# A change to a kernel

A Trainium2 kernel in raw Bass. Each change is traced through the code before it is run; then its result is given, and at the end why.

## The inputs

From the reference program:

~~~python
D_MODEL = 2048
BATCH = 1
SEQ = 128
DEPTH = 1
DEC_BATCH = 1
DEC_SEQ = 256
PAST_LEN = 128
GRID_W = 64
D_MIX = D_MODEL
GLA_WIDTH = D_MIX // 2
GLA_HEADS = 4
GLA_DV = GLA_WIDTH // GLA_HEADS
GLA_DK = GLA_DV // 2
GLA_KDIM = GLA_HEADS * GLA_DK
GLA_RANK = 16
GLA_TAU = 16.0
GLA_CHUNK = 64
HY_WIDTH = D_MIX - GLA_WIDTH
HY_ORDER = 2
HY_SHORT = 3
HY_BANDS = 16
HY_PE_DIM = 1 + 2 * HY_BANDS
HY_FILTER_HIDDEN = 64
HY_TARGET = 1e-2
HY_FAST_PCT = 0.3
HY_SLOW_PCT = 1.5
N_GROUPS = 4
EXP_PER_GROUP = 4
N_EXPERTS = N_GROUPS * EXP_PER_GROUP
TOP_K_IN_GROUP = 2
D_EXPERT = D_MODEL // 4
N_IN_COLS = 2 * GLA_KDIM + 2 * GLA_WIDTH + 2 * GLA_RANK + (HY_ORDER + 1) * HY_WIDTH
EPS = 1e-6
kernel_name = 'hybrid_gla_hyena_hmoe_diffusion_step'
~~~

The reference program's inputs, by name, type and shape:

~~~text
x_prompt: float32 [1, 128, 2048]
x_sample: float32 [1, 256, 2048]
c: float32 [1, 2048]
state_gla_fwd: float32 [1, 1, 4, 128, 256]
state_gla_bwd: float32 [1, 1, 4, 128, 256]
c_ctx: float32 [2048]
w_ada: float32 [1, 2048, 12288]
b_ada: float32 [1, 12288]
g_pre_mix: float32 [1, 2048]
g_post_mix: float32 [1, 2048]
g_pre_ffn: float32 [1, 2048]
g_post_ffn: float32 [1, 2048]
w_in: float32 [1, 2048, 6176]
w_dec_f: float32 [1, 16, 512]
b_dec_f: float32 [1, 512]
w_dec_b: float32 [1, 16, 512]
b_dec_b: float32 [1, 512]
g_gla: float32 [1, 256]
hy_conv_w: float32 [1, 3, 3072]
hy_conv_b: float32 [1, 3072]
hy_w1: float32 [1, 33, 64]
hy_b1: float32 [1, 64]
hy_w2: float32 [1, 64, 64]
hy_b2: float32 [1, 64]
hy_w3: float32 [1, 64, 4096]
hy_freq: float32 [1, 64]
hy_bias: float32 [1, 2, 1024]
g_hy: float32 [1, 1024]
w_out: float32 [1, 2048, 2048]
w_router_grp: float32 [1, 2048, 4]
b_router_grp: float32 [1, 4]
w_router_exp: float32 [1, 2048, 16]
b_router_exp: float32 [1, 16]
w_exp_gate: float32 [1, 16, 2048, 512]
w_exp_up: float32 [1, 16, 2048, 512]
w_exp_down: float32 [1, 16, 512, 2048]
~~~

## The kernel

This version passes the check below. Parts that the changes do not touch are left out, as marked.

~~~python
import math
from contextlib import ExitStack
import numpy as np
import concourse.bass as bass
from concourse import mybir
F32 = mybir.dt.float32
I32 = mybir.dt.int32
ALU = mybir.AluOpType
ACT = mybir.ActivationFunctionType
AX = mybir.AxisListType
P = 128
D = 2048
KT = D // P
SEQ, DEC = 128, 256
NT = (SEQ + DEC) // P
TOK = NT * P
# ... lines 17 to 21 left out
HYW = 1024
HALF = HYW // 2
BANDS, HID = 16, 64
PE_DIM = 1 + 2 * BANDS
# ... lines 26 to 29 left out
NCOL = 512
COL_Q, COL_K, COL_V, COL_G = 0, 512, 1024, 2048
COL_LR, COL_HY = 3072, 3104
SLOT = 4096
RING = 3
BLK = 64
# ... lines 36 to 42 left out
TILES = [[0], [1, 2]]
# ... lines 44 to 49 stand in the diff
    sel = np.zeros((P, 2, P), np.float32)
# ... lines 51 to 67 left out
    even, odd = np.outer(i, w), np.outer(i + 0.5, w)
    ahead = [np.cos(even), np.sin(even), np.cos(odd), np.sin(odd)]
    back = [m.T / n for m, n in zip(ahead[:2] + ahead, (P, P, 2 * P, 2 * P, 2 * P, 2 * P))]
    dft = np.stack(ahead + back, 1)
    pe, decay = np.zeros((PE_DIM, TOK), np.float32), np.zeros((P, NT, HYW), np.float32)
    bands = np.linspace(1e-4, BANDS - 1, BANDS, dtype=np.float32).astype(np.float64)
    rate = np.abs(np.linspace(math.log(1e-2) / 1.5, math.log(1e-2) / 0.3, HYW, dtype=np.float32))
    for tiles in TILES:
# ... lines 76 to 87 left out
    def op(self, ins, sem=None):
        sem = self.step if sem is None else sem
        ins.then_inc(sem, 1)
        self.n[sem.name] = self.n.get(sem.name, 0) + 1
        self.last = (sem, self.n[sem.name])
    def sync(self):
        self.e.wait_ge(*self.last)
ARENA = 26624
MIX = 6144
AT_ARENA = RING * SLOT
AT_HT = AT_ARENA + ARENA
AT_MOD = AT_HT + KT * TOK
# ... lines 100 to 103 left out
def build(nc, T):
    ctx = ExitStack()
    with ctx:
        def sb(name, shape, dt=F32):
            return ctx.enter_context(nc.sbuf_tensor("s_" + name, shape, dt))
        sems = {}
        def S(name):
            if name not in sems:
                sems[name] = ctx.enter_context(nc.semaphore(name))
            return sems[name]
# ... lines 114 to 116 left out
        hT = mem[:, AT_HT:AT_MOD].rearrange("p (k t) -> p k t", k=KT)
# ... lines 118 to 121 left out
        ones = sb("ones", [P, P])
# ... lines 123 to 126 left out
        colB = sb("colB", [P, 96])
        hdn = sb("hdn", [P, TOK])
        stat = sb("stat", [P, 64])
# ... lines 130 to 135 left out
        ident, tri = base[:, 0:P], base[:, P:2 * P]
# ... lines 137 to 144 left out
        ps = ctx.enter_context(nc.psum_tensor("ps", [P, 8, NCOL], F32))
        def region(start, *shape, rows=P):
            n = int(np.prod(shape))
            assert start + n <= ARENA, (start, n)
            v = arena[0:rows, start:start + n]
            if len(shape) == 1:
                return v
            names = "abcde"[:len(shape)]
            sizes = dict(zip(names, shape))
            return v.rearrange(f"p ({' '.join(names)}) -> p {' '.join(names)}", **sizes)
        x_sb = region(2 * MIX, NT, D)
        y_sb = region(3 * MIX, NT, D)
        h_tm = region(0, NT, D)
        w1s = region(24576, HID, rows=PE_DIM)
        w2s = region(24640, 2 * HID, rows=HID)
        pe_sb = region(24768, TOK, rows=PE_DIM)
        ftmp = region(23552, 2, TOK)
        rowsA = region(25856, P, rows=50)
        rowsB = region(25984, P, rows=96)
        reset = region(26112, TOK)
        one_col = region(26496, 2, 32)
        wlr = region(21504, KT, 2 * RANK)
# ... lines 167 to 172 stand in the diff
        Pb = [region(MIX + 3072 * d, HEADS, TOK) for d in range(2)]
        Bb = [region(MIX + 1536 + 3072 * d, HEADS, TOK) for d in range(2)]
        ksT = [region(2 * MIX + 1536 * d, NT, HEADS * DK) for d in range(2)]
        vtm = region(2 * MIX + 3072, NT, HEADS * DV)
        gtm = region(3 * MIX, NT, HEADS * DV)
# ... lines 178 to 194 stand in the diff
            return v.rearrange(f"p ({' '.join(names)}) -> p {' '.join(names)}", **dict(zip(names, shape)))
        wr = at(AT_GAIN, KT, 32)
# ... lines 197 to 233 left out
        h_dram = nc.dram_tensor("h_rows", [TOK, D], F32).ap()
# ... lines 235 to 240 stand in the diff
        def nth_read(reader, key):
            names = used[uses[key][0]]
            return sum(reader in uses[k][1] for k in names[:uses[key][2]])
        def wait_read(eng, reader, key):
            eng.wait_ge(S(f"free_{reader}{uses[key][0]}"), nth_read(reader, key))
        def take(pe, bank, key, readers=("dve",)):
            assert key not in uses, key
            if used[bank]:
                for r in uses[used[bank][-1]][1]:
                    wait_read(pe, r, used[bank][-1])
            uses[key] = (bank, readers, len(used[bank]) + 1)
            used[bank].append(key)
        def filled(key):
            return S(f"full{uses[key][0]}")
        def read(eng, key):
            bank, _, nth = uses[key]
            eng.wait_ge(S(f"full{bank}"), nth)
            return bank
        def freed(reader, key):
            return S(f"free_{reader}{uses[key][0]}")
# ... lines 261 to 270 left out
        def slot_done(ins, key=None):
# ... lines 272 to 295 left out
        def piece_src(n):
            q, a, b = chunk_place(n // PIECES)
            rows = n % PIECES * 2 * P
            cols = q * D + 2 * a * NCOL
# ... lines 300 to 315 left out
        def _(pe):
            mm, tr = nc.tensor.matmul, nc.tensor.transpose
            pe.wait_ge(S("in_base"), 16)
# ... lines 319 to 330 stand in the diff
                take(pe, bank, key)
                pe.wait_ge(S("chunk_ready"), m + 1)
                for c in range(2):
                    for j in range(2):
                        r = 32 * (2 * a + j)
                        mi = mm(ps[r:r + 32, bank, b * 256:(b + 1) * 256], one_col[:, c, :],
                                chunk_sums(m)[:, c, j * 256:(j + 1) * 256], start=(c == 0), stop=(c == 1),
                                skip_group_check=True)
                mi.then_inc(filled(key), 1)
            ada_at = [0]
            def ada_step():
# ... lines 342 to 344 left out
                for n in range(8):
# ... lines 346 to 351 left out
                    if k == KT - 1 and n == 3:
                        m.then_inc(filled(key), 1)
                slot_done(m, key if k == KT - 1 else None)
# ... lines 355 to 373 stand in the diff
                    m = tr(ps[:, bank, m_ * P:(m_ + 1) * P], mod[:, q, m_ * P:(m_ + 1) * P], ident)
                m.then_inc(filled(f"modT{q}"), 1)
# ... lines 376 to 379 left out
            def project_half(key, kind, w, col0, kh, readers=("act",), between=None, banks=(0, 1, 2, 3),
                             head=iter(()), turn=iter(())):
                n = 4 if kind == "fm" else NT
                v = next_slot(pe, w_block(w, kh * 8 * P, col0))
                for m_ in range(n):
                    bk = f"{key}_{m_}"
                    if kh == 0:
                        take(pe, banks[m_], bk, readers)
                    if m_ == 2 and between:
                        between()
                    for k in range(8):
                        kk = kh * 8 + k
                        if key == "q" and m_ == 0:
                            pe.wait_ge(S("h_modulated"), kk + 1)
                        if kind == "fm":
                            m = mm(ps[:, banks[m_], 0:TOK], v[:, k, m_ * P:(m_ + 1) * P], hT[:, kk, :],
                                   start=(kk == 0), stop=(kk == KT - 1))
                        else:
                            m = mm(ps[:, banks[m_], :], hT[:, kk, m_ * P:(m_ + 1) * P], v[:, k, :],
                                   start=(kk == 0), stop=(kk == KT - 1))
                        if k == 7 and (m_ < n - 1 or kh == 0):
                            if kh == 1:
                                m.then_inc(filled(bk), 1)
                            if m_ == n - 1:
                                slot_done(m)
                        elif k == 7:
                            slot_done(m, bk)
                        if (m_ * 8 + k + 1) % n == 0:
                            next(head, None)
                    next(turn, None)
                if (key, kh) in ADA_SUMS:
                    ada_sum(ADA_SUMS[key, kh])
# ... lines 412 to 459 left out
            def gla_output(h, t):
# ... lines 461 to 470 left out
                for d, c in inter:
                    r = CHUNK * (c % 2)
                    m = mm(ps[r:r + CHUNK, o, 0:DV], Pb[d][:, h, c * CHUNK:(c + 1) * CHUNK],
                           Sst[:, d, STATE_IN[d][c], :], start=False, stop=(d, c) == inter[-1],
                           skip_group_check=True)
                m.then_inc(filled(f"o{h}{t}"), 1)
# ... lines 477 to 485 left out
            def hy_turn(hb, part, banks=(2, 3, 2), chunk=None):
                for t in range(NT):
                    if t == 0:
                        wait_read(pe, "dve", f"hy{hb}{part}_3")
# ... lines 490 to 494 left out
                    m.then_inc(filled(key), 1)
                    if t == NT - 1 and chunk is not None:
                        ada_sum(chunk)
                    yield
# ... lines 499 to 530 stand in the diff
                    wait_read(pe, "act", f"zx{ho // 2}0{NT - 1}")
                for t, table, row, bank in ((0, COS, 0, 3), (0, SIN, 1, 2), (1, COS, 2, 4), (2, COS_ODD, 3, 7),
                                            (1, SIN, 4, 5), (2, SIN_ODD, 5, 6)):
                    transform(zx[:, 0, t, :], table, f"Z{ho}{row}", bank, ("act",) if t == 2 else ("dve",))
            def conv_back(ho):
                for t in range(NT):
                    pe.wait_ge(S("Y_ready"), 6 * ho + 2 * t + 2)
# ... lines 538 to 541 left out
                    m.then_inc(filled(f"c{ho}{t}"), 1)
            project_half("g1", "tm", w_in, COL_G + NCOL, 0)
            project_half("g1", "tm", w_in, COL_G + NCOL, 1, head=gla_head(0))
            for hb, part, ho in HYENA_BLOCKS:
                where = (f"hy{hb}{part}", "fm", w_in, COL_HY + part * HYW + hb * HALF)
                both = ("act", "dve")
# ... lines 548 to 557 left out
                if ho == 0:
                    project_half(*where, 0, both, turn=hy_turn(0, 1, (7, 7, 7), 11))
                else:
# ... lines 561 to 569 stand in the diff
            def turn_y(g, banks):
                pe.wait_ge(*((S("ygla_ready"), NT * HEADS), (S("yhy_ready"), NT))[g])
                for kt in range(8):
# ... lines 573 to 579 left out
                    m.then_inc(filled(f"yT{g}{kt}"), 1)
# ... lines 581 to 681 left out
            pe.sem_inc(S("x_turns"), 1)
# ... lines 683 to 793 left out
        def _(sp):
# ... lines 795 to 843 left out
            for t in range(NT):
                if t == NT - 1:
                    sp.wait_ge(filled("h223"), uses["h223"][2])
                    load_weights(1, 2)
                wait_read(sp, "act", f"h2{t}3")
                sp.dma_start(h_dram[t * P:(t + 1) * P, :], h_tm[:, t, :]).then_inc(S("h_stored"), 16)
# ... lines 850 to 865 left out
            for half in range(2):
                c = slice(half * (D // 2), (half + 1) * (D // 2))
                sp.wait_ge(S("out_ready"), half + 3)
# ... lines 869 to 871 left out
        def _(pool):
            g = Engine(pool, S("pool_step"))
# ... lines 874 to 880 stand in the diff
            for c in range(2):
# ... lines 882 to 890 left out
            for i, name in enumerate(("g_pre_mix", "g_post_mix", "g_pre_ffn", "g_post_ffn")):
# ... lines 892 to 897 stand in the diff
            pool.wait_ge(S("wdec_zero"), 1)
            for j in range(4):
# ... lines 900 to 913 stand in the diff
                else:
                    wait_read(pool, "dve", f"o{h - 1}2")
                for d, name in enumerate(("state_gla_fwd", "state_gla_bwd")):
                    pool.dma_start(Sst[:, d, 2, :], T[name][0, 0, h]).then_inc(S("in_s0"), 16)
                wait_read(pool, "dve", f"upd{h}11")
                for d, name in enumerate(("new_fwd", "new_bwd")):
                    pool.dma_start(T[name][0, 0, h], Sst[:, d, 1, :]).then_inc(S("state_out"), 16)
            for i in range(3):
                rows = slice((NE - 1) * BLK + i * DEC, (NE - 1) * BLK + (i + 1) * DEC)
                pool.dma_start(y_dram[rows, :], T["x_sample"][0]).then_inc(S("y_filled"), 16)
            pool.wait_ge(S("in_base"), 16)
            pool.dma_start(y_dram[Y_ROWS:Y_ROWS + 1, :].rearrange("o (r n) -> (o r) n", r=8), base[2:10, 2 * P:4 * P]
# ... lines 926 to 944 stand in the diff
                               ).then_inc(S("gate_rows"), 16)
            wait_read(pool, "dve", "c32")
            for t in range(NT):
                pool.dma_start(x_sb[:, t, :], x_rows[t]).then_inc(S("in_x_again"), 16)
# ... lines 949 to 961 left out
            pool.dma_start(br[:, 0:NG], T["b_router_grp"].broadcast_to([P, NG])).then_inc(S("in_router"), 16)
            pool.dma_start(br[:, NG:NG + NE], T["b_router_exp"].broadcast_to([P, NE])).then_inc(S("in_router"), 16)
# ... lines 964 to 967 left out
            def fetch(b):
                pool.wait_ge(S("x_turns"), b * 2 + 1)
# ... lines 970 to 1002 left out
        def _(act):
            a = Engine(act, S("act_step"))
# ... lines 1005 to 1018 stand in the diff
            act.wait_ge(S("sT_zero"), 1)
            for c in range(2):
                a.op(A(sT[:, :, c], colA[:, 16 * c:16 * c + 16], ACT.Silu), S("sT_ready"))
            act.wait_ge(S("sin_arg"), 1)
            a.op(A(ftmp[0:HID, 1, :], ftmp[0:HID, 0, :], ACT.Sin), S("hid_ready"))
            def squares(src, junk, col):
                a.sync()
                a.op(A(junk, src, ACT.Square, accum_out=stat[:, col:col + 1]))
            def roots(col, n, width):
# ... lines 1028 to 1049 stand in the diff
            for d in range(2):
                for h in range(HEADS):
# ... lines 1052 to 1113 left out
                conv_middle(0, 1, m_)
# ... lines 1115 to 1136 stand in the diff
                    key = f"yT{g}{kt}"
                    b = read(act, key)
# ... lines 1139 to 1146 left out
            def h_columns2(t, groups=(0, 2)):
                for g in groups:
                    b = read(act, f"h2T{t}{g}")
                    for i in range(4):
                        kt = 4 * g + i
# ... lines 1152 to 1251 left out
            for n, t in enumerate(ORDER):
                for half in range(2):
                    act.wait_ge(S("rows_up"), 2 * n + half + 1)
# ... lines 1255 to 1264 left out
        def _(dve):
# ... lines 1266 to 1268 left out
            def inverse_roots(col, n):
                rms_n[0] += 1
                dve.wait_ge(S("rms"), rms_n[0])
                v.op(ve.reciprocal(stat[:, col:col + n], stat[:, col:col + n]))
                v.sync()
# ... lines 1274 to 1281 stand in the diff
                v.op(ve.tensor_scalar(u, ps[0:n_rows, b, 0:TOK], fcol[0:n_rows, bcol:bcol + 1], fcol[0:n_rows, 2:3],
                                      ALU.add, ALU.mult),
                     freed("dve", key))
                v.sync()
                v.op(ve.tensor_scalar(n, u, 1 / (2 * math.pi), MAGIC, ALU.mult, ALU.add))
                v.sync()
                v.op(ve.tensor_scalar(n, n, MAGIC, None, ALU.subtract))
                v.sync()
                v.op(ve.scalar_tensor_tensor(out=u, in0=n, scalar=-TWO_PI_HI, in1=u, op0=ALU.mult, op1=ALU.add))
                v.sync()
                v.op(ve.scalar_tensor_tensor(out=u, in0=n, scalar=-TWO_PI_LO, in1=u, op0=ALU.mult, op1=ALU.add))
                v.sync()
                v.op(ve.tensor_scalar(u, u, PI_SAFE, -PI_SAFE, ALU.min, ALU.max), S("sin_arg"))
            dve.wait_ge(S("in_mlp"), 16 * 9)
            sine_argument("hid1", 0, HID)
            def mod_chunk(m):
# ... lines 1298 to 1301 left out
                r, cols = slice(64 * a, 64 * a + 64), slice(256 * h, 256 * h + 256)
# ... lines 1303 to 1318 left out
            def ada_steps():
                for m in range(CHUNKS):
# ... lines 1321 to 1324 left out
                    for i in range(PIECES):
                        n = PIECES * m + i
                        dve.wait_ge(S(f"piece{n % 4}"), 32 * (n // 4 + 1))
                        for k in range(2):
# ... lines 1329 to 1338 left out
                            if i == PIECES - 1 and k == 1:
                                v.sync()
                                dve.sem_inc(S("chunk_ready"), 1)
                            yield
            ada = ada_steps()
# ... lines 1344 to 1353 stand in the diff
                b = read(dve, f"modT{q}")
# ... lines 1355 to 1360 left out
            wait_read(dve, "act", f"xT{KT - 1}")
            for kt in range(KT):
                for c, toks in ((0, slice(0, SEQ)), (1, slice(SEQ, TOK))):
                    v.op(ve.tensor_scalar(hT[:, kt, toks], hT[:, kt, toks], modT[:, 1, c, kt:kt + 1],
# ... lines 1365 to 1370 stand in the diff
                    wait_read(dve, "act", f"la{d}{h}")
# ... lines 1372 to 1374 left out
            dve.wait_ge(S("pool_const"), 1)
# ... lines 1376 to 1440 left out
            def meanwhile(h, event):
                if h == 2:
                    run(1)
                    if event % 2 == 1:
                        short_conv(0, 0, event // 2)
                else:
                    run((2, 1, 2, 1, 1, 1, 2, 2)[event])
# ... lines 1448 to 1456 left out
            def short_conv(hb, part, m_):
# ... lines 1458 to 1463 left out
                for tap, w in ((0, colB[:, c:c + 1]), (2, colB[:, 48 + c:49 + c])):
# ... lines 1465 to 1468 left out
                    v.op(ve.scalar_tensor_tensor(out=yw[:, :, to(CHUNK)], in0=uw[:, :, fr(CHUNK)], scalar=w,
                                                 in1=yw[:, :, to(CHUNK)], op0=ALU.mult, op1=ALU.add),
# ... lines 1471 to 1523 stand in the diff
                v.op(ve.tensor_tensor(Yb[:, 0, :], Yb[:, 0, :], temps[0], ALU.subtract), S("Y_ready"))
                v.op(ve.tensor_tensor(Yb[:, 1, :], Yb[:, 1, :], temps[1], ALU.add), S("Y_ready"))
# ... lines 1526 to 1532 left out
                products(Yb[:, 2, :], Yb[:, 3, :], 2, temps[0], temps[2], (temps[1], temps[3]))
# ... lines 1534 to 1540 stand in the diff
                for i, (plus, minus) in enumerate(((temps[0], temps[4]), (temps[2], temps[1]))):
                    v.op(ve.tensor_tensor(Yb[:, 2 + i, :], plus, minus, ALU.add), S("Y_ready"))
                for i, (plus, minus) in enumerate(((temps[0], temps[4]), (temps[2], temps[1]))):
                    v.op(ve.tensor_tensor(Yb[:, 4 + i, :], plus, minus, ALU.subtract), S("Y_ready"))
            def gate_conv(ho):
                if ho == 1:
                    dve.wait_ge(S("state_out"), 32 * HEADS)
                for t in range(NT):
                    b = read(dve, f"c{ho}{t}")
                    dst = zx[:, 0, t, :] if ho % 2 == 0 else z2[:, t, ho // 2, :]
# ... lines 1551 to 1576 left out
            for hb, part, ho in HYENA_BLOCKS[2:]:
                if ho > 0:
                    long_conv(ho - 1)
# ... lines 1580 to 1589 stand in the diff
            inverse_roots(20, NT)
# ... lines 1591 to 1595 left out
            def h_columns2(t, groups=(1, 3)):
                for g in groups:
                    b = read(dve, f"h2T{t}{g}")
                    for i in range(4):
                        kt = 4 * g + i
# ... lines 1601 to 1816 left out
    T = {name: nc.dram_tensor("in_" + name, a.shape, mybir.dt.from_np(a.dtype), kind="ExternalInput").ap()
         for name, a in arrays.items()}
    for name, shape in _OUTS:
        T[name] = nc.dram_tensor("out_" + name, shape, F32, kind="ExternalOutput").ap()
# ... lines 1821 to 1823 left out
~~~

## The check

Each version is built for the chip and then run in the instruction-level simulator with its race detector on. The run must end, and the outputs must be finite and agree with the reference within bounds. A version can fail by a data race, a semaphore race, a deadlock, NaN or inf, wrong values, a read of memory that it has not written, or a refusal by the build. The simulator fills memory that was never written with NaN and refuses most reads of bytes that still belong to an earlier tile. The race detector takes semaphore waits and drains, with what follows from them, as order. Queue order serves between TensorE's matmuls and transposes, except in the row-tile case below; on another engine it does not order a compute instruction's write after an earlier compute instruction's read, whatever the distance. It also counts as data races, when nothing orders them, two engines on one PSUM bank and 32-partition quadrant, reads included; two matmuls from different row tiles of one tiling mode into one bank and quadrant; and two Pool instructions in which different Q7 cores both read or both write the same 16 partitions, the cores being counted from each operand's start partition. A wait on an engine's compute instruction covers its earlier compute instructions. Most reads of SBUF or PSUM bytes last written under another tensor's name are refused, padding included.

## Change 1, to the kernel above

~~~diff
--- before.py
+++ after.py
@@ -44,6 +44,8 @@
 NROW = 6
 COS, SIN, COS_ODD, SIN_ODD, BACK = 0, 1, 2, 3, 4
 NTAB = 10
+N_FILT = 4
+SPECTRUM_AT = (1, 3, 5, 0, 4, 2)
 def shape_constants():
     ident = np.eye(P, dtype=np.float32)
     tri = np.triu(np.ones((P, P), np.float32), 1)
@@ -167,6 +169,20 @@
         wdec = region(22016, 2, NCOL)
         lrT = region(23040, TOK)
         fcol = region(23424, 4)
+        decay = region(0, NT, HYW)
+        w3 = region(3072, 2, HYW)
+        ahead = region(5120, 4, P)
+        bias_rows = [region(25152, HALF), region(5632, HALF)]
+        scale_rows = [region(21504, HALF), region(22016, HALF)]
+        norm_part = region(22528, 2, P)
+        pick = region(22784, 4, P)
+        hT_flat = hT.rearrange("p k t -> p (k t)")
+        ff = [hT_flat[:, 0:3072].rearrange("p (t d n) -> p t d n", t=NT, d=2), region(MIX, NT, 2, HALF),
+              region(MIX + 3072, NT, 2, HALF), region(0, NT, 2, HALF)]
+        fs = [hT_flat[:, 3072:4608].rearrange("p (t n) -> p t n", t=NT), region(18432, NT, HALF),
+              region(19968, NT, HALF), region(3072, NT, HALF)]
+        other_abs = hT_flat[:, 4608:6144].rearrange("p (t n) -> p t n", t=NT)
+        x_junk = region(MIX + 3072, D)
         qf = region(0, HEADS, TOK)
         kf = region(1536, HEADS, TOK)
         Tb = [region(3072 + 1536 * d, HEADS, TOK) for d in range(2)]
@@ -178,17 +194,12 @@
         Sst = region(21504, 2, 6, DV)
         zx = region(0, 3, NT, HALF)
         hyT = region(4608, 4, TOK)
-        Gs = region(MIX, NROW, HALF)
-        ff = region(MIX + 3072, NT, 2, HALF)
+        spectrum = region(MIX, NROW, HALF)
+        Gs = [spectrum[:, i, :] for i in SPECTRUM_AT]
         Yb = region(MIX + 3072, NROW, HALF)
-        fs = region(MIX + 6144, NT, HALF)
-        temps = [fs[:, 0, :], fs[:, 1, :], fs[:, 2, :], region(15104, HALF), region(15616, HALF), region(17920, HALF)]
-        odd_rows = [temps[3], ff[:, 1, 1, :]]
+        temps = [region(i, HALF) for i in (12288, 12800, 13312, 15104, 15616, 17920)]
         dft = region(MIX + 7680, NTAB, P)
-        decay = region(16384, NT, HALF)
         z2 = region(21504, NT, 2, HALF)
-        w3 = region(24576, HALF)
-        biasr = region(25600, HALF)
         def at(start, *shape, rows=P):
             v = mem[0:rows, start:start + int(np.prod(shape))]
             names = "abc"[:len(shape)]
@@ -235,6 +246,7 @@
         y_dram = nc.dram_tensor("y_slots", [Y_ROWS + 1, D], F32).ap()
         gate_dram = nc.dram_tensor("gate_rows", [2, D], F32).ap()
         prompt_gate = nc.dram_tensor("prompt_gate", [1, D], F32).ap()
+        spec_dram = nc.dram_tensor("filter_spectra", [N_FILT, P, NROW * HALF], F32).ap()
         x_rows = [T["x_prompt"][0], T["x_sample"][0, 0:P], T["x_sample"][0, P:2 * P]]
         out_rows = [T["y_prompt"][0], T["y_sample"][0, 0:P], T["y_sample"][0, P:2 * P]]
         uses, used = {}, {b: [] for b in range(8)}
@@ -319,12 +331,6 @@
             pe.wait_ge(S("in_rowsA"), 16 * 6)
             take(pe, 5, "colA")
             tr(ps[:, 5, 0:50], rowsA, ident[0:50, 0:50]).then_inc(filled("colA"), 1)
-            pe.wait_ge(S("in_rowsB"), 32)
-            take(pe, 4, "colB")
-            tr(ps[:, 4, 0:96], rowsB, ident[0:96, 0:96]).then_inc(filled("colB"), 1)
-            pe.wait_ge(S("in_mlp"), 16 * 9)
-            take(pe, 3, "hid1")
-            mm(ps[0:HID, 3, 0:TOK], w1s, pe_sb, start=True, stop=True).then_inc(filled("hid1"), 1)
             def ada_sum(m):
                 q, a, b = chunk_place(m)
                 key, bank = chunk_key(m), 7
@@ -355,19 +361,107 @@
             def x_turn(kt):
                 take(pe, kt % 2, f"xT{kt}", ("act",))
                 for t in range(NT):
-                    m = tr(ps[:, kt % 2, t * P:(t + 1) * P], h_tm[:, t, kt * P:(kt + 1) * P], ident)
+                    m = tr(ps[:, kt % 2, t * P:(t + 1) * P], x_sb[:, t, kt * P:(kt + 1) * P], ident)
                 m.then_inc(filled(f"xT{kt}"), 1)
+            def x_turns(kts):
+                for kt in kts:
+                    x_turn(kt)
+            def hidden_layer(n):
+                take(pe, 3, f"hid{n}")
+                if n == 1:
+                    pe.wait_ge(S("in_mlp"), 16 * 9)
+                    m = mm(ps[0:HID, 3, 0:TOK], w1s, pe_sb, start=True, stop=True)
+                else:
+                    pe.wait_ge(S("hid_ready"), 1)
+                    m = mm(ps[:, 3, 0:TOK], w2s, ftmp[0:HID, 1, :], start=True, stop=True)
+                m.then_inc(filled(f"hid{n}"), 1)
+            def filter_taps(ho):
+                hb, o = divmod(ho, 2)
+                if ho == 0:
+                    pe.wait_ge(S("in_w3"), 32)
+                    pe.wait_ge(S("hdn_ready"), 1)
+                for t in range(NT):
+                    for d in range(2):
+                        half, key, bank = slice(HID * d, HID * (d + 1)), f"f{ho}{t}{d}", 2 + (2 * t + d) % 4
+                        take(pe, bank, key)
+                        mm(ps[:, bank, :], hdn[half, t * P:(t + 1) * P], w3[half, o, hb * HALF:(hb + 1) * HALF],
+                           start=True, stop=True).then_inc(filled(key), 1)
+            def filter_norms(ho):
+                if ho == 0:
+                    pe.wait_ge(S("pool_const"), 1)
+                pe.wait_ge(S("absf_ready"), NT * (ho + 1))
+                take(pe, 4, f"norm{ho}")
+                for s, tiles in enumerate(TILES):
+                    for t in tiles:
+                        for j in range(4):
+                            m = mm(ps[32 * j:32 * j + 32, 4, s * P:(s + 1) * P], ones[:, 0:32],
+                                   fs[ho][:, t, j * P:(j + 1) * P], start=(t == tiles[0]), stop=(t == tiles[-1]),
+                                   skip_group_check=True)
+                m.then_inc(filled(f"norm{ho}"), 1)
+            def filter_scales(ho):
+                pe.wait_ge(S("norm_inverted"), ho + 1)
+                if ho == 0:
+                    pe.wait_ge(S("pick_ready"), 1)
+                for s in range(2):
+                    bank = (5, 2)[s]
+                    take(pe, bank, f"R{ho}{s}", ("act",))
+                    for j in range(4):
+                        m = mm(ps[:, bank, j * P:(j + 1) * P], pick[:, j, :], norm_part[:, s, :], start=True, stop=True,
+                               skip_group_check=True)
+                    m.then_inc(filled(f"R{ho}{s}"), 1)
+            def filter_spectrum(ho):
+                if ho == 0:
+                    pe.wait_ge(S("in_ahead"), 16)
+                for t, table, row, bank in ((0, COS, 0, 3), (0, SIN, 1, 4), (1, COS, 2, 5), (2, COS_ODD, 3, 2),
+                                            (1, SIN, 4, 3), (2, SIN_ODD, 5, 4)):
+                    pe.wait_ge(S("fsd_ready"), 2 * NT * ho + 2 * t + 1 + table % 2)
+                    take(pe, bank, f"G{ho}{row}")
+                    mm(ps[:, bank, :], ahead[:, table, :], fs[ho][:, t, :] if table % 2 == 0 else ff[ho][:, t, 0, :],
+                       start=True, stop=True).then_inc(filled(f"G{ho}{row}"), 1)
             pe.wait_ge(S("sT_ready"), 2)
             for k in range(KT):
                 ada_step()
-                if k == KT - 8:
-                    pe.wait_ge(S("hid_ready"), 1)
-                    take(pe, 3, "hid2")
-                    mm(ps[:, 3, 0:TOK], w2s, ftmp[0:HID, 1, :], start=True, stop=True).then_inc(filled("hid2"), 1)
+                if k < 2:
+                    hidden_layer(k + 1)
+                elif k == 2:
+                    filter_taps(0)
+                elif k == 3:
+                    pe.wait_ge(S("in_rowsB"), 32)
+                    take(pe, 5, "colB")
+                    tr(ps[:, 5, 0:96], rowsB, ident[0:96, 0:96]).then_inc(filled("colB"), 1)
+                elif k == 4:
+                    filter_norms(0)
+                elif k == 5:
+                    filter_taps(1)
+                elif k == 6:
+                    filter_scales(0)
+                    filter_spectrum(0)
+                elif k == 7:
+                    filter_norms(1)
+                elif k == 8:
+                    filter_taps(2)
+                elif k == 9:
+                    filter_scales(1)
+                    filter_spectrum(1)
                     pe.wait_ge(S("x_scaled"), NT)
-                if KT - 8 <= k < KT - 1:
-                    for kt in range(3 * (k - KT + 8), min(KT, 3 * (k - KT + 8) + 3)):
-                        x_turn(kt)
+                    x_turns(range(0, 3))
+                elif k == 10:
+                    filter_norms(2)
+                    filter_taps(3)
+                    x_turns(range(3, 6))
+                elif k == 11:
+                    filter_scales(2)
+                    filter_spectrum(2)
+                    x_turns(range(6, 9))
+                elif k == 12:
+                    filter_norms(3)
+                    x_turns(range(9, 12))
+                elif k == 13:
+                    x_turns(range(12, 15))
+                elif k == 14:
+                    x_turns(range(15, KT))
+                    filter_scales(3)
+                    filter_spectrum(3)
             def mod_columns(q, bank):
                 take(pe, bank, f"modT{q}")
                 for m_ in range(4):
@@ -499,32 +593,9 @@
             def transform(src, table, key, bank, readers):
                 take(pe, bank, key, readers)
                 mm(ps[:, bank, :], dft[:, table, :], src, start=True, stop=True).then_inc(filled(key), 1)
-            def filter_taps(ho):
-                pe.wait_ge(S("in_w3"), 32 * (ho + 1))
-                if ho == 0:
-                    pe.wait_ge(S("hdn_ready"), 1)
-                for t in range(NT):
-                    for d in range(2):
-                        half, key = slice(HID * d, HID * (d + 1)), f"f{ho}{t}{d}"
-                        take(pe, (7, 4, 5, 6, 7, 4)[2 * t + d], key)
-                        mm(ps[:, uses[key][0], :], hdn[half, t * P:(t + 1) * P], w3[half, :], start=True,
-                           stop=True).then_inc(filled(key), 1)
-            def filter_norms(ho):
-                pe.wait_ge(S("absf_ready"), NT * (ho + 1))
-                for s, tiles in enumerate(TILES):
-                    take(pe, 5 + s, f"norm{ho}{s}")
-                    for t in tiles:
-                        m = mm(ps[:, 5 + s, :], ones[:, :], fs[:, t, :], start=(t == tiles[0]), stop=(t == tiles[-1]))
-                    m.then_inc(filled(f"norm{ho}{s}"), 1)
-            def filter_spectrum(ho):
+            def conv_ahead(ho):
                 if ho == 0:
                     pe.wait_ge(S("in_dft"), 16)
-                for t, table, row, bank in ((0, COS, 0, 4), (0, SIN, 1, 7), (1, COS, 2, 5), (2, COS_ODD, 3, 6),
-                                            (1, SIN, 4, 0), (2, SIN_ODD, 5, 1)):
-                    pe.wait_ge(S("fsd_ready"), 2 * NT * ho + 2 * t + 1 + table % 2)
-                    transform(fs[:, t, :] if table % 2 == 0 else ff[:, t, 0, :], table, f"G{ho}{row}", bank,
-                              ("act",) if t == 2 else ("dve",))
-            def conv_ahead(ho):
                 if ho % 2:
                     wait_read(pe, "dve", f"c{ho - 1}2")
                 else:
@@ -561,9 +632,7 @@
                     project_half(*where, 0, both)
                 if ho > 0:
                     conv_back(ho - 1)
-                filter_taps(ho)
-                project_half(*where, 1, readers=("act", "dve"), between=lambda: filter_norms(ho))
-                filter_spectrum(ho)
+                project_half(*where, 1, both)
                 for _ in hy_turn(hb, part):
                     pass
                 conv_ahead(ho)
@@ -874,7 +943,6 @@
             g.op(nc.gpsimd.memset(sT[:, :, :], 0.0), S("sT_zero"))
             g.op(nc.gpsimd.memset(mod[:, :, :], 0.0), S("rows_zero"))
             g.op(nc.gpsimd.memset(gain[:, :, :], 0.0), S("rows_zero"))
-            g.op(nc.gpsimd.memset(wdec, 0.0), S("wdec_zero"))
             g.op(nc.gpsimd.memset(ones[:, :], 1.0))
             g.op(nc.gpsimd.memset(one_col[:, :, :], 0.0))
             g.sync()
@@ -892,6 +960,41 @@
                 for c in range(2):
                     pool.dma_start(gain[c:P:32, i, :], T[name].rearrange("a (j n) -> (a j) n", j=4)
                                    ).then_inc(S("in_rows"), 16)
+            def load_bias(ho):
+                hb, o = divmod(ho, 2)
+                pool.dma_start(bias_rows[ho % 2], T["hy_bias"][0, o:o + 1, hb * HALF:(hb + 1) * HALF].broadcast_to([P, HALF])
+                               ).then_inc(S(f"in_bias{ho % 2}"), 16)
+            def taps_combined(ho):
+                pool.wait_ge(filled(f"norm{ho}"), uses[f"norm{ho}"][2])
+                g.op(nc.gpsimd.memset(ff[ho][0:1, 0:2, 1, :], 0.0))
+                g.sync()
+                for t in range(NT):
+                    plus, minus = ff[ho][:, t, 0, :], ff[ho][:, t, 1, :]
+                    g.op(nc.gpsimd.tensor_tensor(fs[ho][:, t, :], plus, minus, ALU.add), S("fsd_ready"))
+                    g.op(nc.gpsimd.tensor_tensor(plus, plus, minus, ALU.subtract), S("fsd_ready"))
+            def spectrum_combined(ho):
+                pool.wait_ge(S("spec_parts"), ho + 1)
+                for even, odd, minus in ((ff[ho][:, 2, 1, :], fs[ho][:, 0, :], ff[ho][:, 2, 0, :]),
+                                         (ff[ho][:, 0, 0, :], fs[ho][:, 2, :], ff[ho][:, 1, 0, :])):
+                    g.op(nc.gpsimd.tensor_tensor(minus, even, odd, ALU.subtract), S("spec_whole"))
+                    g.op(nc.gpsimd.tensor_tensor(even, even, odd, ALU.add), S("spec_whole"))
+            def store_spectrum(ho):
+                pool.wait_ge(S("spec_whole"), 4 * (ho + 1))
+                pool.dma_start(spec_dram[ho], ff[ho].rearrange("p t d n -> p (t d n)")).then_inc(S(f"spec_out{ho}"), 16)
+            load_bias(0)
+            load_bias(1)
+            taps_combined(0)
+            spectrum_combined(0)
+            load_bias(2)
+            store_spectrum(0)
+            taps_combined(1)
+            spectrum_combined(1)
+            load_bias(3)
+            taps_combined(2)
+            spectrum_combined(2)
+            taps_combined(3)
+            spectrum_combined(3)
+            g.op(nc.gpsimd.memset(wdec, 0.0), S("wdec_zero"))
             pool.wait_ge(S("h_modulated"), 1)
             pool.dma_start(wlr, w_in[:, COL_LR:COL_LR + 2 * RANK].rearrange("(k p) n -> p k n", p=P)
                            ).then_inc(S("in_lr"), 16)
@@ -900,14 +1003,9 @@
                 r = 32 * j
                 pool.dma_start(wdec[r:r + RANK, 0, :], T["w_dec_f"][0]).then_inc(S("in_dec"), 16)
                 pool.dma_start(wdec[r + RANK:r + 2 * RANK, 1, :], T["w_dec_b"][0]).then_inc(S("in_dec"), 16)
+            for ho in range(1, N_FILT):
+                store_spectrum(ho)
             pool.dma_start(masks[:, :, :], T["k_masks"]).then_inc(S("in_masks"), 16)
-            w3v = T["hy_w3"][0].rearrange("h (d o c) -> h d o c", d=2, o=2)
-            def load_w3(hb, o):
-                for d in range(2):
-                    pool.dma_start(w3[HID * d:HID * (d + 1), :], w3v[:, d, o, hb * HALF:(hb + 1) * HALF]
-                                   ).then_inc(S("in_w3"), 16)
-            pool.wait_ge(S("hdn_ready"), 1)
-            load_w3(0, 0)
             for h in range(HEADS):
                 if h == 0:
                     pool.wait_ge(S("ks_ready"), 2)
@@ -926,19 +1024,12 @@
                            ).then_inc(S("y_filled"), 16)
             wait_read(pool, "dve", "o32")
             wait_read(pool, "act", "o32")
-            pool.dma_start(decay, T["k_decay"][:, :, 0:HALF]).then_inc(S("in_decay"), 16)
             pool.dma_start(dft, T["k_dft"].rearrange("p (i m) -> p i m", m=P)).then_inc(S("in_dft"), 16)
-            for hb in range(2):
-                for o in range(2):
-                    ho = 2 * hb + o
-                    cols = slice(hb * HALF, (hb + 1) * HALF)
-                    if ho > 0:
-                        pool.wait_ge(S("taps_read"), ho)
-                        load_w3(hb, o)
-                        if ho == 2:
-                            pool.dma_start(decay, T["k_decay"][:, :, cols]).then_inc(S("in_decay"), 16)
-                        pool.wait_ge(S("G_done"), ho)
-                    pool.dma_start(biasr, T["hy_bias"][0, o:o + 1, cols].broadcast_to([P, HALF])).then_inc(S("in_bias"), 16)
+            for ho in range(N_FILT):
+                pool.wait_ge(S(f"spec_out{ho}"), 16)
+                if ho > 0:
+                    pool.wait_ge(S("G_read"), ho)
+                pool.dma_start(spectrum.rearrange("p r n -> p (r n)"), spec_dram[ho]).then_inc(S("in_spectrum"), 16)
             pool.wait_ge(S("mod_ready"), 2)
             for c in range(2):
                 pool.dma_start(gate_dram[c].rearrange("(j n) -> j n", j=4), mod[c:P:32, 2, :]
@@ -1005,14 +1096,19 @@
             A = nc.scalar.activation
             def load(dst, src, sem):
                 act.dma_start(dst, src).then_inc(S(sem), 16)
-            load(rowsB[0:72, :], T["hy_conv_w"][0].rearrange("j (m p) -> (j m) p", p=P), "in_rowsB")
-            load(rowsB[72:96, :], T["hy_conv_b"][0].rearrange("(m p) -> m p", p=P), "in_rowsB")
             b2, freq = T["hy_b2"].rearrange("a h -> h a"), T["hy_freq"].rearrange("a h -> h a")
             for dst, src in ((w1s, T["hy_w1"][0]), (w2s[:, 0:HID], T["hy_w2"][0]), (w2s[:, HID:2 * HID], T["hy_w2"][0]),
                              (pe_sb, T["k_pe"]), (fcol[0:HID, 0:1], T["hy_b1"].rearrange("a h -> h a")),
                              (fcol[0:HID, 1:2], b2), (fcol[HID:P, 1:2], b2), (fcol[0:HID, 2:3], freq),
                              (fcol[HID:P, 2:3], freq)):
                 load(dst, src, "in_mlp")
+            w3v = T["hy_w3"][0].rearrange("h (d n) -> h d n", d=2)
+            for d in range(2):
+                load(w3[HID * d:HID * (d + 1), :, :].rearrange("p o n -> p (o n)"), w3v[:, d, :], "in_w3")
+            load(decay, T["k_decay"], "in_decay")
+            load(ahead.rearrange("p i m -> p (i m)"), T["k_dft"][:, 0:4 * P], "in_ahead")
+            load(rowsB[0:72, :], T["hy_conv_w"][0].rearrange("j (m p) -> (j m) p", p=P), "in_rowsB")
+            load(rowsB[72:96, :], T["hy_conv_b"][0].rearrange("(m p) -> m p", p=P), "in_rowsB")
             for t in range(NT):
                 load(x_sb[:, t, :], x_rows[t], "in_x")
             wait_read(act, "dve", "colA")
@@ -1028,22 +1124,48 @@
                 a.sync()
                 s = stat[:, col:col + n]
                 a.op(A(s, s, ACT.Sqrt, bias=stat[:, 62:63], scale=1.0 / width), S("rms"))
-            act.wait_ge(S("in_x"), 16 * NT)
-            for t in range(NT):
-                squares(x_sb[:, t, :], h_tm[:, t, :], t)
-            act.wait_ge(S("eps_ready"), 1)
-            roots(0, NT, D)
-            act.wait_ge(S("sin_arg"), 2)
-            a.op(A(hdn[:, :], ftmp[:, 0, :], ACT.Sin), S("hdn_ready"))
-            def h_columns(name):
-                for kt in range(KT):
-                    b = read(act, f"{name}{kt}")
-                    a.op(A(hT[:, kt, :], ps[:, b, 0:TOK], ACT.Copy), freed("act", f"{name}{kt}"))
-            h_columns("xT")
             def copy_out(key, dst, func=ACT.Copy):
                 b = read(act, key)
                 n = dst.shape[-1]
                 a.op(A(dst, ps[:, b, 0:n], func), freed("act", key))
+            act.wait_ge(S("sin_arg"), 2)
+            a.op(A(hdn[:, :], ftmp[:, 0, :], ACT.Sin), S("hdn_ready"))
+            def tap_sizes(ho):
+                for t in range(NT):
+                    for d in range(2):
+                        wait_read(act, "dve", f"f{ho}{t}{d}")
+                        if d == 1 and ho > 0:
+                            act.wait_ge(S("absf_ready"), NT * ho)
+                        a.op(A((fs[ho], other_abs)[d][:, t, :], ff[ho][:, t, d, :], ACT.Abs), S("abs_done"))
+            def scales_out(ho):
+                for i in range(2):
+                    copy_out(f"R{ho}{i}", scale_rows[i])
+            def x_columns(kts):
+                for kt in kts:
+                    b = read(act, f"xT{kt}")
+                    if kt == 0:
+                        act.wait_ge(S("spec_out0"), 16)
+                    if kt == 12:
+                        act.wait_ge(S("absf_ready"), NT * N_FILT)
+                    a.op(A(hT[:, kt, :], ps[:, b, 0:TOK], ACT.Copy), freed("act", f"xT{kt}"))
+            tap_sizes(0)
+            act.wait_ge(S("in_x"), 16 * NT)
+            for t in range(NT):
+                squares(x_sb[:, t, :], x_junk, t)
+            act.wait_ge(S("eps_ready"), 1)
+            roots(0, NT, D)
+            tap_sizes(1)
+            scales_out(0)
+            tap_sizes(2)
+            scales_out(1)
+            x_columns(range(0, 3))
+            tap_sizes(3)
+            x_columns(range(3, 6))
+            scales_out(2)
+            x_columns(range(6, KT))
+            scales_out(3)
+            for ho in range(1, N_FILT):
+                act.wait_ge(S(f"spec_out{ho}"), 16)
             for m_ in range(4):
                 copy_out(f"q_{m_}", qf[:, m_, :])
             copy_out("lr", lrT)
@@ -1115,22 +1237,15 @@
             for t in range(NT):
                 rows_out(0, 1, t)
             for hb, part, ho in HYENA_BLOCKS[2:]:
-                if ho is not None:
-                    for t in range(NT):
-                        for d in range(2):
-                            wait_read(act, "dve", f"f{ho}{t}{d}")
-                            a.op(A((fs, Gs)[d][:, t, :], ff[:, t, d, :], ACT.Abs), S("abs_done"))
                 for m_ in range(4):
                     conv_middle(hb, part, m_)
-                for i in range(2):
-                    copy_out(f"G{ho}{3 + 2 * i}", odd_rows[i])
                 if hb == 1:
                     wait_read(act, "dve", f"c{ho - 1}2")
                 for t in range(NT):
                     rows_out(hb, part, t)
                 for i in range(2):
-                    if i == 0:
-                        act.wait_ge(S("G_done"), ho + 1)
+                    if i == 0 and ho > 0:
+                        act.wait_ge(S("Y_ready"), 6 * ho)
                     copy_out(f"Z{ho}{3 + 2 * i}", temps[2 + i])
             def y_columns(g):
                 for kt in range(8):
@@ -1274,8 +1389,7 @@
             v.op(ve.memset(stat[:, 62:63], EPS), S("eps_ready"))
             b = read(dve, "colA")
             v.op(ve.tensor_copy(colA[:, :], ps[:, b, 0:50]), freed("dve", "colA"))
-            b = read(dve, "colB")
-            v.op(ve.tensor_copy(colB[:, :], ps[:, b, 0:96]), freed("dve", "colB"))
+            v.op(ve.tensor_copy(pick, ident[:, 0:P:32].unsqueeze(2).to_broadcast([P, 4, P])), S("pick_ready"))
             def sine_argument(key, bcol, n_rows):
                 b = read(dve, key)
                 u, n = ftmp[0:n_rows, 0, :], ftmp[0:n_rows, 1, :]
@@ -1344,10 +1458,55 @@
             def run(n):
                 for _ in range(n):
                     next(ada)
+            sine_argument("hid2", 1, P)
+            def tap_products(ho):
+                hb = ho // 2
+                if ho == 0:
+                    dve.wait_ge(S("in_decay"), 16)
+                for t in range(NT):
+                    for d in range(2):
+                        key = f"f{ho}{t}{d}"
+                        b = read(dve, key)
+                        v.op(ve.tensor_tensor(ff[ho][:, t, d, :], ps[:, b, :], decay[:, t, hb * HALF:(hb + 1) * HALF],
+                                              ALU.mult), freed("dve", key))
+                for t in range(NT):
+                    dve.wait_ge(S("abs_done"), 2 * (NT * ho + t + 1))
+                    v.op(ve.tensor_tensor(fs[ho][:, t, :], fs[ho][:, t, :], other_abs[:, t, :], ALU.add), S("absf_ready"))
+            def invert_norms(ho):
+                b = read(dve, f"norm{ho}")
+                if ho > 0:
+                    wait_read(dve, "act", f"R{ho - 1}1")
+                v.op(ve.reciprocal(norm_part.rearrange("p s n -> p (s n)"), ps[:, b, 0:2 * P]), freed("dve", f"norm{ho}"))
+                v.sync()
+                dve.sem_inc(S("norm_inverted"), 1)
+            def spectrum_parts(ho):
+                f, q = ff[ho], fs[ho]
+                for row, s_, dst in ((0, 0, f[:, 0, 1, :]), (1, 0, f[:, 1, 1, :]), (2, 1, f[:, 2, 1, :]),
+                                     (3, 1, q[:, 0, :]), (4, 1, f[:, 0, 0, :]), (5, 1, q[:, 2, :])):
+                    b = read(dve, f"G{ho}{row}")
+                    wait_read(dve, "act", f"R{ho}{s_}")
+                    v.op(ve.tensor_tensor(dst, ps[:, b, :], scale_rows[s_], ALU.mult), freed("dve", f"G{ho}{row}"))
+                v.sync()
+                dve.wait_ge(S(f"in_bias{ho % 2}"), 16 * (ho // 2 + 1))
+                for i, dst in enumerate((f[:, 0, 1, :], f[:, 2, 1, :])):
+                    v.op(ve.tensor_tensor(dst, dst, bias_rows[ho % 2], ALU.add), S("spec_parts") if i == 1 else None)
+            tap_products(0)
+            b = read(dve, "colB")
+            v.op(ve.tensor_copy(colB[:, :], ps[:, b, 0:96]), freed("dve", "colB"))
+            invert_norms(0)
+            tap_products(1)
+            spectrum_parts(0)
             inverse_roots(0, NT)
             for t in range(NT):
-                v.op(ve.tensor_scalar(h_tm[:, t, :], x_sb[:, t, :], stat[:, t:t + 1], None, ALU.mult), S("x_scaled"))
-            sine_argument("hid2", 1, P)
+                v.op(ve.tensor_scalar(x_sb[:, t, :], x_sb[:, t, :], stat[:, t:t + 1], None, ALU.mult), S("x_scaled"))
+            invert_norms(1)
+            tap_products(2)
+            spectrum_parts(1)
+            invert_norms(2)
+            tap_products(3)
+            spectrum_parts(2)
+            invert_norms(3)
+            spectrum_parts(3)
             mod_row(0)
             mod_row(1)
             def mod_columns(q, i):
@@ -1365,6 +1524,8 @@
                                           modT[:, 0, c, kt:kt + 1], ALU.mult, ALU.add),
                          S("h_modulated") if c == 1 else None)
             run(26)
+            for ho in range(1, N_FILT):
+                dve.wait_ge(S(f"spec_out{ho}"), 16)
             for d in range(2):
                 for h in range(HEADS):
                     b = read(dve, f"la{d}{h}")
@@ -1471,53 +1632,14 @@
                          freed("dve", key) if tap == 2 else None)
                     if tap == 0:
                         v.sync()
-            def filter_sums(ho, meanwhile):
-                dve.wait_ge(S("in_decay"), 16 * (ho // 2 + 1))
-                for t in range(NT):
-                    for d in range(2):
-                        key = f"f{ho}{t}{d}"
-                        b = read(dve, key)
-                        v.op(ve.tensor_tensor(ff[:, t, d, :], ps[:, b, :], decay[:, t, :], ALU.mult), freed("dve", key))
-                v.sync()
-                dve.sem_inc(S("taps_read"), 1)
-                for t in range(NT):
-                    dve.wait_ge(S("abs_done"), 2 * (NT * ho + t + 1))
-                    v.op(ve.tensor_tensor(fs[:, t, :], fs[:, t, :], Gs[:, t, :], ALU.add), S("absf_ready"))
-                v.op(ve.memset(ff[0:1, 0:2, 1, :], 0.0))
-                v.sync()
-                meanwhile()
-                dve.wait_ge(filled(f"norm{ho}1"), uses[f"norm{ho}1"][2])
-                for t in range(NT):
-                    v.op(ve.tensor_tensor(fs[:, t, :], ff[:, t, 0, :], ff[:, t, 1, :], ALU.add), S("fsd_ready"))
-                    v.op(ve.tensor_tensor(ff[:, t, 0, :], ff[:, t, 0, :], ff[:, t, 1, :], ALU.subtract), S("fsd_ready"))
-                for s in range(2):
-                    b = read(dve, f"norm{ho}{s}")
-                    v.op(ve.reciprocal(temps[4 + s], ps[:, b, :]), freed("dve", f"norm{ho}{s}"))
-            def filter_spectrum(ho):
-                dve.wait_ge(S("in_bias"), 16 * (ho + 1))
-                for row in range(2):
-                    b = read(dve, f"G{ho}{row}")
-                    v.op(ve.tensor_tensor(Gs[:, row, :], ps[:, b, :], temps[4], ALU.mult), freed("dve", f"G{ho}{row}"))
-                for i in range(2):
-                    e = read(dve, f"G{ho}{2 + 2 * i}")
-                    wait_read(dve, "act", f"G{ho}{3 + 2 * i}")
-                    v.op(ve.tensor_tensor(Gs[:, 2 + i, :], ps[:, e, :], odd_rows[i], ALU.add))
-                    v.op(ve.tensor_tensor(Gs[:, 4 + i, :], ps[:, e, :], odd_rows[i], ALU.subtract),
-                         freed("dve", f"G{ho}{2 + 2 * i}"))
-                    v.sync()
-                    for row in (2 + i, 4 + i):
-                        v.op(ve.tensor_tensor(Gs[:, row, :], Gs[:, row, :], temps[5], ALU.mult))
-                v.sync()
-                for row in (0, 2, 4):
-                    v.op(ve.tensor_tensor(Gs[:, row, :], Gs[:, row, :], biasr, ALU.add), S("G_done") if row == 4 else None)
-                v.sync()
             def products(re, im, g, out_re, out_im, swap, re_read=None, im_read=None):
-                v.op(ve.tensor_tensor(out_re, re, Gs[:, g, :], ALU.mult))
-                v.op(ve.tensor_tensor(swap[0], im, Gs[:, g + 1, :], ALU.mult))
-                v.op(ve.tensor_tensor(out_im, re, Gs[:, g + 1, :], ALU.mult), re_read)
-                v.op(ve.tensor_tensor(swap[1], im, Gs[:, g, :], ALU.mult), im_read)
+                v.op(ve.tensor_tensor(out_re, re, Gs[g], ALU.mult))
+                v.op(ve.tensor_tensor(swap[0], im, Gs[g + 1], ALU.mult))
+                v.op(ve.tensor_tensor(out_im, re, Gs[g + 1], ALU.mult), re_read)
+                v.op(ve.tensor_tensor(swap[1], im, Gs[g], ALU.mult), im_read)
                 v.sync()
             def long_conv(ho):
+                dve.wait_ge(S("in_spectrum"), 16 * (ho + 1))
                 zr, zi = read(dve, f"Z{ho}0"), read(dve, f"Z{ho}1")
                 products(ps[:, zr, :], ps[:, zi, :], 0, Yb[:, 0, :], Yb[:, 1, :], temps[0:2],
                          freed("dve", f"Z{ho}0"), freed("dve", f"Z{ho}1"))
@@ -1534,7 +1656,7 @@
                 v.op(ve.tensor_tensor(temps[0], temps[0], temps[1], ALU.subtract))
                 v.op(ve.tensor_tensor(temps[2], temps[2], temps[3], ALU.add))
                 v.sync()
-                products(Yb[:, 4, :], Yb[:, 5, :], 4, temps[4], temps[1], (temps[5], temps[3]))
+                products(Yb[:, 4, :], Yb[:, 5, :], 4, temps[4], temps[1], (temps[5], temps[3]), None, S("G_read"))
                 v.op(ve.tensor_tensor(temps[4], temps[4], temps[5], ALU.subtract))
                 v.op(ve.tensor_tensor(temps[1], temps[1], temps[3], ALU.add))
                 v.sync()
@@ -1580,10 +1702,9 @@
                     if ho == 2:
                         mod_chunk(12)
                     gate_conv(ho - 1)
-                filter_sums(ho, lambda: run(4))
+                run(4)
                 for m_ in range(4):
                     short_conv(hb, part, m_)
-                filter_spectrum(ho)
             long_conv(3)
             run(8)
             gate_conv(3)
~~~

### Trace

1. The hunks in order.
- Constants: `N_FILT`, `SPECTRUM_AT`.
- Regions: decay, w3, ahead, two bias rows, two scale rows, `norm_part`, `pick`, four `ff`, four `fs` (set 0 inside hT) and `other_abs`. `Gs` becomes a permuted list over `spectrum`.
- New DRAM `spec_dram`.
- PE: filter work moves into the 16 `ada_step` trips, banks 2 to 5; x turns read `x_sb`; conv loops lose their filters.
- Pool: `taps_combined`, `spectrum_combined`, bias loads, stores, later reloads (`in_spectrum`, `G_read`); the wdec memset moves.
- ACT: loads of w3, decay and ahead, `tap_sizes`, `scales_out`, split `x_columns`, `spec_out` waits.
- DVE: `pick`, `tap_products`, `invert_norms`, `spectrum_parts`, old filter functions removed.

2. Regions, in floats. decay is 0..3072, w3 3072..5120, ahead 5120..5632, bias row 1 5632..6144. ff[1] is 6144..9216, ff[2] 9216..12288, x_sb 12288..18432, fs[1] 18432..19968, fs[2] 19968..21504. The scale rows are 21504..22528, norm_part ends at 22784, pick at 23296, before fcol at 23424. Bias row 0 is 25152..25664, after pe_sb and before rowsA at 25856. The deliberate overlaps are ff[3] on decay, fs[3] on w3 and x_junk on ff[2].

3. Does fs[3] (3072..4608) overwrite w3 while PE still reads it? filter_taps(3) has hb=1, o=1 and reads 3072+1024+512 = 4608..5120, just above. Earlier readers of the rest are older PE instructions, covered by ACT's wait through `wait_read(act, "dve", f"f{ho}{t}{d}")`. Disjoint, then.

4. Does ff[3] overwrite decay early? At hb=1 the d=0 product of tile t reads decay at t*1024+512 and writes t*1024+0, a half used only by filters 0 and 1. The d=1 product reads and writes t*1024+512 in place. No wait stands between the d=0 read and the d=1 write on VectorE, and the full-bank wait concerns PE only. Under the stated detector rule this write after an earlier read is itself unordered. It is a second suspect, though the old filter_sums also had such an adjacent pair.

5. PE, ACT and DVE progress. Taps(0) fill banks 2,3,4,5,2,3; DVE frees them. abs_done 2,4,6 come from tap_sizes(0), and absf_ready reaches 3 for norms(0). norm_inverted 1 opens scales(0), with R00 in bank 5 and R01 in bank 2; ACT reads both after tap_sizes(1), whose taps were issued at k=5. Middle trip: at k=10 taps(3) are issued before xT3..5, so ACT's tap_sizes(3) after x_columns(0..3) can finish, then xT3 is read and xT5 can take bank 1. Last trip: scales(3) needs norm_inverted 4, issued after spectrum_parts(2), whose R2 reads follow x_columns(3..6). No cycle appears.

6. hT reuse. ff[0] and fs[0] cover kt 0..11; ACT waits `spec_out0` at kt 0, and that store waits for spec_whole 4. other_abs covers kt 12..15, closed by `act.wait_ge(S("absf_ready"), NT * N_FILT)`. x_junk to ff[2]: DVE waits for rms before tap_products(2). The stores of filters 1 to 3 are awaited by both ACT and DVE before q and la work. wdec's memset follows spec_parts 4, so the scale rows, norm_part and pick are finished with.

7. Now the ff buffer between Pool and DVE. Pool runs per tile: `fs[ho][:, t, :], plus, minus, ALU.add`, increment fsd_ready, then `plus, plus, minus, ALU.subtract`, increment again. `minus` is `ff[ho][:, t, 1, :]`. For ho=0: t=0 gives values 1 and 2, t=1 gives 3 and 4, t=2 gives 5 and 6. All six instructions read a `minus` slice.

8. PE waits `2 * NT * ho + 2 * t + 1 + table % 2`. Row 0 (t=0, COS) waits for 1, row 1 (t=0, SIN) for 2, row 2 (t=1, COS) for 3, row 3 for 5, row 4 for 4, row 5 for 6. These cover what each matmul reads, but do they cover what DVE then overwrites?

9. DVE in spectrum_parts writes row 0 to `f[:, 0, 1, :]`, row 1 to `f[:, 1, 1, :]`, row 2 to `f[:, 2, 1, :]`. Its waits per row are `read(dve, f"G{ho}{row}")` and the ACT read of R.
- Row 0: the G00 increment carries Pool only up to fsd 1. Pool's subtract of t=0 (fsd 2) reads f[:,0,1,:], which DVE overwrites.
- Row 1: G01 carries fsd 2. Pool's add and subtract of t=1 (fsd 3 and 4) both read f[:,1,1,:], which DVE overwrites.
- Row 2: G02 carries fsd 3. Pool's t=2 pair (5 and 6) reads f[:,2,1,:], also overwritten.

10. Could another path supply the order? R00 and R01 are matmuls issued in filter_scales, before any fsd_ready wait on PE, so ACT's copies bring nothing of these Pool instructions. Bank 3 holds G00 and then G04, but G04's `take` waits for DVE to have read G00, so the count cannot carry later PE state. in_bias0 for ho=0 belongs to a DMA issued before taps_combined(0). tap_products(1), which DVE runs in between, waits on taps, abs_done and decay; none of these comes from Pool's combine. norm_inverted travels the other way. The Trainium skill's architecture page says engines run in parallel and meet only through semaphores, so the elapsed time is not an order. It follows that Pool's reads and DVE's writes in ff are unordered in all four filters.

11. The partition sides do overlap: both operands span 128 partitions and the same 512 columns. PE's own reads of ff concern `[:, t, 0, :]`; f[:,0,0,:] is rewritten by row 4, after G01 on the same in-order PE, so that one is covered. Pool's later spectrum_combined waits for spec_parts, which orders DVE's writes before Pool's second pass but not after the first.

12. Later parts, briefly. The permuted rows are stored as flat index 2t+d in ff: G0 at 1, G1 at 3, G2 at 5 (sum), G3 at 0 (sum), G4 at 4 (difference), G5 at 2 (difference). `SPECTRUM_AT` says the same. The reload waits for `G_read`, set by the last reader of Gs, and long_conv waits for 16*(ho+1). Values look right.

13. Weighing. No hang, build refusal or unwritten read is found, and the numbers in a timely run would be right. The fault met first is the unordered pair in step 9: Pool reading `minus` slices against DVE overwriting them in spectrum_parts(0). It holds by the clocks whatever the timing, with the unsynced DVE pair of step 4 as a weaker second. The forecast is a report by the race detector.

Verdict before the run: it fails with a data race (chance of passing: 12 in 100).

### Result

The version failed with a data race.

~~~text
RaceCondition: Single-core race (core 0)
WRITE(s_mem) without proper synchronization with prior op READ(s_mem) which is Pool instruction #30, but this WRITE is only synchronized with Pool instructions through #29.
Prior Instruction I-5286 :  PL TensorTensor out=[dt.float32@s_mem_set+38912:[[50176, 128], [1, 512]]] in=[dt.float32@s_mem_set+38912:[[50176, 128], [1, 512]], dt.float32@s_mem_set+39424:[[50176, 128], [1, 512]]] op=AluOpType.subtract  update:S[fsd_ready]++1
Current Instruction I-6264 : DVE TensorTensor wait:S[free_act5]>=1 out=[dt.float32@s_mem_set+39424:[[50176, 128], [1, 512]]] in=[dt.float32@ps_set+1536:[[4096, 128], [1, 512]], dt.float32@s_mem_set+33792:[[50176, 128], [1, 512]]] op=AluOpType.mult  update:S[free_dve3]++1
~~~

## Trying a fix

Step 9 found this for row 0. Pool #30 is the t=0 subtract that reads 39424, `ff[0][:, 0, 1, :]`; I-6264 is DVE's overwrite, ordered only through #29. `spectrum_parts` must wait for all six `fsd_ready` counts, which also closes rows 1 and 2 in every filter.

~~~diff
--- before.py
+++ after.py
@@ -1482,4 +1482,5 @@
             def spectrum_parts(ho):
                 f, q = ff[ho], fs[ho]
+                dve.wait_ge(S("fsd_ready"), 2 * NT * (ho + 1))
                 for row, s_, dst in ((0, 0, f[:, 0, 1, :]), (1, 0, f[:, 1, 1, :]), (2, 1, f[:, 2, 1, :]),
                                      (3, 1, q[:, 0, :]), (4, 1, f[:, 0, 0, :]), (5, 1, q[:, 2, :])):
~~~

The count 6, 12, 18 or 24 is reached by the last subtract of `taps_combined(ho)`, so every first-pass Pool access precedes DVE's rewrites. Pool needs only `norm{ho}` and earlier work there, so no cycle arises, and later increments follow the counted ones on Pool. The remaining risk is a hidden fault elsewhere, such as step 4's decay pair; Pool #29 and #30 have the same in-place shape, and the message does not object to them. Chance of passing: 77 in 100.

The patched version passed the check.

The race-free run confirms that the wait closes the gap in all four filters; it was not run on a chip. It adds more order than needed: row 0 needs `fsd_ready` 2 and row 1 needs 4 (for `ho` 0), so the patch gives up their overlap with Pool's later tiles. Row 2 needs all six. The in-place decay pair also went unreported, which does not explain why. The printed code shows no further place with this slip.

## Why change 1 failed

Only waits and drains, with what follows from them, give order between engines; this comes from the check's text. Before the change DVE combined the taps itself and put its products into `Gs`. The one tap slice overwritten while the spectrum was formed, `ff[:, 1, 1, :]`, was written by ACT after a matmul that waited for the sixth count.

The Trainium skill's architecture page calls unsynchronized access to the same memory a real hazard, so a chip could be harmed: the subtract would read a spectrum product instead of a tap (not run).

The trace in hindsight. The forecast was right. Steps 8 to 10 decided it and hold in their conclusion: for rows 0 to 2, the count that releases a row's matmul is below the count of the last Pool reader of that row's target. Step 10 has one false detail: `tap_products(1)` does not wait on decay, because the `in_decay` wait stands under `if ho == 0`. Its conclusion is unchanged, since that wait carries nothing of Pool's combine either.

Step 4's doubt, "this write after an earlier read is itself unordered", concerns `tap_products(3)` reading and then overwriting decay's second half on DVE. The patched version keeps that pair and was not reported. The printed lines show no wait that orders it, so the reason stays open, and the pass settles nothing about the chip. The pass also bears out step 5's absence of a cycle and step 12's values for the patched version. Step 5's claim that no cycle appears also rested on the body of `ada_step`, most of which is left out.

To carry over. When work moves to another engine that counts up one semaphore over several instructions, check each later overwrite of an input against the count of that input's last reader. The count that released the consumer of the output may be lower.
